# A change to a kernel

A Trainium2 kernel in raw Bass. Each change is traced through the code before it is run; then its result is given, and at the end why.

## The inputs

From the reference program:

~~~python
D_MODEL = 1024
BATCH = 1
SEQ = 256
DEPTH = 1
N_HEADS = 16
HEAD_DIM = 64
ATTN_WIDTH = N_HEADS * HEAD_DIM
MOBA_BLOCK = 256
MOBA_TOPK = 3
MOBA_QBLOCK = 32
SSD_EXPAND = 2
SSD_INNER = SSD_EXPAND * D_MODEL
SSD_HEAD_DIM = 64
SSD_HEADS = SSD_INNER // SSD_HEAD_DIM
SSD_GROUPS = 8
SSD_STATE = 128
SSD_CONV = 4
SSD_CHUNK = 256
SSD_GN = SSD_GROUPS * SSD_STATE
SSD_CONV_CH = SSD_INNER + 2 * SSD_GN
PEER_HEADS = 8
PEER_NKEYS = 128
PEER_EXPERTS = PEER_NKEYS * PEER_NKEYS
PEER_QDIM = 256
PEER_TOPK = 16
PEER_TBLOCK = 128
N_BRANCH = 2
EPS = 1e-6
IN_COLS = 3 * ATTN_WIDTH + SSD_INNER + SSD_CONV_CH + SSD_HEADS + N_BRANCH * D_MODEL
DEPTH_2 = 2
GRID_W = 64
CTX_LEN = 256
NA_HEADS = 8
NA_HEAD_DIM = 64
NA_WIDTH = NA_HEADS * NA_HEAD_DIM
NA_KH = 8
NA_KW = 16
HG_HEADS = 4
HG_KEY_DIM = 128
HG_VAL_DIM = 128
HG_KEY = HG_HEADS * HG_KEY_DIM
HG_VAL = HG_HEADS * HG_VAL_DIM
HG_CHUNK = 32
D_FF = 2816
CONV_W = 3
N_EVEN = (DEPTH_2 + 1) // 2
N_ODD = DEPTH_2 // 2
def setup_inputs(seed=0):
    out = dict(first_inputs(seed))
    for name, value in second_inputs(seed + 1).items():
        if name != "x":
            out[name + "_2"] = value
    return out
def setup_inputs(seed=0):
    import zlib
    import numpy as np
    out = dict(_drawn_inputs(seed))
    spreads = {}
    factors = {'norm1_g': 2.905,
     'q_norm_g': 8.0,
     'k_norm_g': 8.0,
     'conv_b': 3.471,
     'ssd_norm_g': 4.97,
     'norm2_g': 8.0,
     'ctx_2': 2.689,
     'norm_mix_w_2': 5.177,
     'norm_ffn_w_2': 6.795,
     'na_rpb_2': 8.0,
     'hg_lb_logits_2': 8.0,
     'hg_norm_w_2': 8.0,
     'od_conv_b_2': 64.0,
     'ffn_conv_b_2': 8.0,
     'final_norm_w_2': 8.149,
     'd_skip': 3.729}
    for name, (base, spread) in spreads.items():
        noise = np.random.default_rng([zlib.crc32(name.encode()), seed]).standard_normal(out[name].shape)
        drawn = base * np.exp(spread * noise) if base else spread * noise
        out[name] = __import__('jax').numpy.asarray(drawn.astype(out[name].dtype))
    for name, factor in factors.items():
        out[name] = (out[name] * factor).astype(out[name].dtype)
    return out
~~~

## The kernel

This version passes the check below. Parts that the changes do not touch are left out, as marked.

~~~python
import numpy as np
import concourse.bass as bass
from concourse import mybir
from contextlib import ExitStack
NRAW = 7
NSPLIT = 4
AHEAD = 3
PC = {}
def _columns():
    at = 0
    for name, n in [("norm1", 8), ("qg", 1), ("kg", 1), ("convw", 128), ("convb", 32), ("dtb", 1), ("alog", 1),
                    ("dskip", 16), ("ssdg", 16), ("norm2", 8), ("c", 16), ("adab", 96), ("nmix", 16),
# ... lines 13 to 27 left out
    def wait_ge(self, sem, n):
        if n > self.passed.get(id(sem), 0):
            self.passed[id(sem)] = n
            self.e.wait_ge(sem, n)
class Chain:
    def __init__(self, sem):
        self.sem, self.n = sem, 0
    def up(self):
        self.n += 1
        return self.sem
class Banks:
    def __init__(self, ps, S):
        self.ps, self.S = ps, S
        self.n, self.at, self.held, self.use, self.units = [0] * 8, 0, set(), {}, {}
    def take(self, key, ids=range(8)):
        while self.at % 8 not in ids or self.at % 8 in self.held:
            self.at += 1
        b = self.at % 8
        self.at += 1
        self.held.add(b)
        self.use[key] = (b, self.n[b])
        self.n[b] += 1
        return self.ps[b]
# ... lines 51 to 55 left out
    def full(self, key, units):
        b, _ = self.use[key]
        self.held.discard(b)
        self.units[key] = units
        return self.S[f"full{b}"]
    def is_full(self, key):
        b, n = self.use[key]
        return self.S[f"full{b}"], n + 1
    def empty(self, key):
        return self.S[f"empty{self.use[key][0]}"]
    def is_empty(self, key):
        b, n = self.use[key]
        return self.S[f"empty{b}"], n + 1
class Stream:
    def __init__(self, m, S):
        self.m, self.S = m, S
        self.units, self.at, self.rank, self.split, self.low = [], {}, {}, [], []
        self.kinds, self.nlow = "V", {"V": 0, "G": 0}
        self.done, self.free, self.nused, self.marks = {}, {}, 0, {}
    def add(self, key, w, at, c0, width, whole=False):
        i = len(self.units)
        self.units.append((w, at, c0, width))
        self.at[key] = i
        if not whole:
            kind = self.kinds[len(self.split) % len(self.kinds)]
            self.rank[i] = len(self.split)
            self.nlow[kind] += 1
            self.low.append((kind, self.nlow[kind]))
            self.split.append(i)
        return i
# ... lines 86 to 98 left out
    def used(self, i):
        self.nused += 1
        self.done[i] = (self.S["used"], self.nused)
        return self.S["used"]
def build(nc, D, out):
# ... lines 104 to 111 left out
    with es:
# ... lines 113 to 121 left out
        modc, mab, small = sb(es, "modc", [128, 2, 48, 2]), sb(es, "mab", [128, 5, 8]), sb(es, "small", [128, 64])
# ... lines 123 to 141 left out
        S = Sems(nc, es)
        B = Banks(ps, S)
        W = Stream(m, S)
        XA, XB, XC, XF = (xah, xal), (xbh, xbl), (xch, xcl), (xfh, xfl)
        def pc(name, i=0, n=1):
            return pcol[:, PC[name] + i:PC[name] + i + n]
        def view(t, off, a, b):
            return t[:, int(off * 256):int(off * 256) + a * b].rearrange("p (a b) -> p a b", b=b)
        def flat(x):
            return x.rearrange("p a b -> p (a b)")
        def pair(P):
            return P[:, :].rearrange("p (a b) -> p a b", b=256)
        def md(l, o, k, c=0):
            return modc[:, l, o + k, c:c + 1]
        ident, iota = cst[:, 0, :], cst[:, 1, :]
        eps, onesc, cc, g8, nA = small[:, 63:64], small[:, 62:63], small[:, 40:56], small[:, 0:1], small[0:32, 2:3]
        J1024, J256, J128, B64 = (J1[:, i, :] for i in range(4))
        K1024, K128 = J2[:, 0, :], J2[:, 2, :]
        xT, hbuf, sq1, sqo = view(ar1, 0, 8, 256), view(ar1, 8, 8, 256), view(ar1, 16, 8, 256), view(ar1, 34, 8, 256)
        acc1 = sc1[:, 5 * 256:7 * 256]
# ... lines 162 to 175 left out
        mix, gs = view(ar1, 18, 4, 512), view(ar1, 8, 4, 512)
        HA = view(arp, 0, 128, 256)
        pq, sco = view(arp, 64, 16, 256), arp[:, 80 * 256:96 * 256].rearrange("p (t s h k) -> p t s h k", t=2, s=2, h=8)
        accp = scp[:, 4 * 256:6 * 256]
# ... lines 180 to 199 left out
        xc, sqx, nbuf = view(ar2, 0, 8, 256), view(ar2, 8, 8, 256), view(ar2, 16, 8, 256)
        nq, nk_, nv = view(ar2, 92, 4, 256), view(ar2, 96, 4, 512), view(ar2, 16, 4, 512)
        hq, hv, hg = view(ar2, 0, 4, 256), view(ar2, 4, 4, 512), view(ar2, 12, 4, 256)
# ... lines 203 to 209 left out
        bias = view(ar2, 24, 16, 256)
        nS, nP = view(ar2, 80, 3, 512), view(ar2, 86, 3, 512)
        nT = [ar2[:, o * 256:o * 256 + 512] for o in (0, 2, 104)]
# ... lines 213 to 215 left out
        oT, sq4, hR = view(ar2, 40, 4, 256), view(ar2, 44, 4, 256), ar2[:, 72 * 256:76 * 256]
        acch, sqb = sc2[:, 2 * 256:4 * 256], view(sc2, 0, 8, 256)
        hb, accf = view(ar3, 1, 8, 256), ar3[:, 10 * 256:12 * 256]
# ... lines 219 to 224 left out
            return x.rearrange("p (c w) -> p c w", w=32)
# ... lines 226 to 246 stand in the diff
            return D[w][at, :, c0:c0 + width] if not isinstance(at, tuple) else D[w][at[0], at[1], :, c0:c0 + width]
        def weave(main, filler):
            for _ in main:
                next(filler, None)
            for _ in filler:
                pass
        def run(steps):
            for _ in steps:
# ... lines 255 to 261 stand in the diff
            return (S["norm_y"], 7 * NORMS.index(name) + k + 1) if k < 7 else B.is_empty((name, "row"))
        def beside(steps, other):
# ... lines 264 to 268 left out
        def pe(e):
            t = Eng(e)
            mm, tp = nc.tensor.matmul, nc.tensor.transpose
            LOW, HIGH = range(4), range(4, 8)
            def product(o, w0, w1, x0, x1, start, stop, skip=False):
                mm(o, w0, x0, start=start, stop=False, skip_group_check=skip)
                mm(o, w0, x1, start=False, stop=False, skip_group_check=skip)
                return mm(o, w1, x0, start=False, stop=stop, skip_group_check=skip)
            def unit(key, w, at, c0, width, cols):
                i = W.add(key, w, at, c0, width)
                t.wait_ge(*W.ready(i))
                return i, *(v.rearrange("p (k c) -> p k c", c=cols) for v in (W.hi(i), W.lo(i)))
            def take(key, ids=range(8)):
# ... lines 282 to 288 stand in the diff
                        n = min(8, nk - k)
                        i, hi, lo = unit((key, half, k), w, c + half, k * 128, n * 128, 128)
                        for q in range(n):
                            need(k + q)
                            last = product(P[:, half * 256:half * 256 + 256], hi[:, q, :], lo[:, q, :], x[0][:, k + q, :],
# ... lines 294 to 299 stand in the diff
                P = take(key)
                i, hi, lo = unit((key, 0), w, c, 0, 1024, 128)
                for half, x in enumerate(xs):
# ... lines 303 to 306 left out
                last.then_inc(B.full(key, len(W.units)), 1)
                W.done[i] = B.is_full(key)
            def rows(key, w, c0, xs, ids=range(8)):
                P = [take((key, n), ids) for n in range(len(xs))]
                for u in range(4):
                    i, hi, lo = unit((key, "w", u), w, 4 * c0 + u, 0, 1024, 512)
# ... lines 313 to 354 left out
            def modulation(stage, ids=range(8)):
                for l, c in MO[stage]:
                    for k in range(4):
                        W.add(("ada", l, c, k), "ada", (l, c), k * 1024, 1024, whole=True)
                        yield
                    P = take(("mod", l, c), ids)
                    t.wait_ge(S["ada"], 4 * (MODN[l, c] + 1))
                    for z in range(both(l, c)):
                        for a in range(4):
                            src = acc_of(stage, l, c) if z == 0 else accz
                            last = mm(P[:, 2 * a + z:2 * a + z + 1], src[:, a * 128:a * 128 + 128], onesc, start=True, stop=True)
                    last.then_inc(B.full(("mod", l, c), len(W.units)), 1)
                    yield
# ... lines 368 to 501 left out
                    next(gas_, None)
# ... lines 503 to 533 stand in the diff
                wk = W.raw(u)
                for tt in range(2):
                    for hf in range(2):
                        key = ("ks", s, tt, hf)
                        P = take(key, HIGH)
                        t.wait_ge(*B.is_empty(("pq", 7)))
# ... lines 540 to 546 left out
            def expert_in(key, i0):
                P = take(key)
                for half in range(2):
                    i, hi, lo = unit(("pu", i0 + half), "pu", i0 + half, 0, 1024, 128)
# ... lines 551 to 581 left out
            def expert_out(n):
                i, hi, lo = unit(("pv", n), "pv", n, 0, 1024, 1024)
                t.wait_ge(S["h_lo"], n + 1)
                for d in range(8):
                    c = slice(d * 128, d * 128 + 128)
                    o = Y[d // 2][:, (d % 2) * 256:(d % 2) * 256 + 256]
                    last = product(o, hi[:, 0, c], lo[:, 0, c], hh[:, n % 4, :], har[n // 32][:, n % 32, :], n == 0 and d % 2 == 0, n == 127,
                                   skip=True)
# ... lines 590 to 595 left out
            mo = modulation("pv", HIGH)
# ... lines 597 to 608 left out
            stat("l0", K1024, sqx, HIGH)
            def l0(k):
                t.wait_ge(*step_of("l0", "x", k))
# ... lines 612 to 634 stand in the diff
                    i = n % 3
                    t.wait_ge(S["n_diag"], n + 1)
                    for k in range(4):
                        last = mm(P[:, k * 128:k * 128 + 128], nP[:, i, k * 128:k * 128 + 128], nD[:, i, :], start=True, stop=True)
                    last.then_inc(B.full(("nt", n), len(W.units)), 1)
# ... lines 640 to 647 left out
                def valued(n):
# ... lines 649 to 651 left out
                    t.wait_ge(*B.is_empty(("nt", n)))
                    t.wait_ge(*B.is_empty(("nv", 3)))
                    for k in range(4):
                        last = mm(P[b0:b0 + 64, qt * 128:qt * 128 + 128], nv[:, k, h * 64:h * 64 + 64],
                                  nT[i][:, k * 128:k * 128 + 128], start=k == 0, stop=k == 3)
                    if n % 4 == 3:
# ... lines 658 to 671 stand in the diff
                for s, src in enumerate((KC, KD)):
                    for d in range(2):
                        for hf in range(2):
# ... lines 675 to 678 left out
                            last.then_inc(B.full(("kt", s, d, hf), len(W.units)), 1)
# ... lines 680 to 707 left out
                for n in range(8):
                    for d in range(2):
                        c = n if d == 0 else 7 - n
                        tt, r = c // 4, 32 * (c % 4)
                        if n < 7:
# ... lines 713 to 716 left out
                            last.then_inc(B.full(("sd", n, d), len(W.units)), 1)
                        t.wait_ge(*B.is_empty(("sd", n - 1, d) if n else ("s0", d)))
                        for h in range(4):
                            o = (h % 2) * 256 + 32 * c
                            last = mm(O[h // 2][:, o:o + 32], SS[:, d, n % 2, h, :], QE[:, d, h * 256 + 32 * c:h * 256 + 32 * c + 32],
                                      start=False, stop=n == 7 and d == 1, skip_group_check=True)
                            if n == 7 and d == 1 and h % 2:
                                last.then_inc(B.full(("o", h // 2), len(W.units)), 1)
# ... lines 725 to 757 stand in the diff
                def normed(k):
                    t.wait_ge(*step_of(f"f{l}", "x", k))
                first_tile(("up", l, 0), "ff_up", 44 * l, XA, normed)
                for i in range(1, 22):
                    tile(("up", l, i), "ff_up", 44 * l + 2 * i, 8, XA, normed)
                    if l == 0:
                        next(late, None)
# ... lines 765 to 771 stand in the diff
                t.wait_ge(*step_of("od", "x", k))
            for name in ("od_b", "od_c", "od_u"):
                for i in range(4):
# ... lines 775 to 781 stand in the diff
                tile(("oo", i), "od_out", 2 * i, 8, XF, convolved)
            ffn(1)
            stat("fin", K1024, sqb)
        def act(e):
# ... lines 786 to 789 left out
            def halves(n):
                while made[0] < len(W.split) and W.split[made[0]] < n:
                    s = made[0]
                    i = W.split[s]
                    a.wait_ge(*W.loaded(i))
                    if s >= NSPLIT:
                        a.wait_ge(*W.done[W.split[s - NSPLIT]])
                    put(W.hi(i), W.raw(i), ACT.Copy).then_inc(S["high"], 1)
                    made[0] += 1
            def bank(key):
                halves(B.units[key] + AHEAD)
                a.wait_ge(*B.is_full(key))
                return B[key]
            def square(name, k, x, sq):
                put(sq[:, k, :], x[:, k, :], ACT.Square).then_inc(S["norm_sq"], 1)
            def residual(name, i, key, x, sq):
                halves(B.units[key] + AHEAD)
                a.wait_ge(S["res"], RES[name] + i + 1)
                square(name, 2 * i, x, sq)
                a.wait_ge(*B.is_empty(key))
                square(name, 2 * i + 1, x, sq)
# ... lines 811 to 817 left out
            def shifted(name, k, buf, dst, add):
                a.wait_ge(*scaled_by(name, k))
                put(dst[0][:, k], buf[:, k], ACT.Identity, bias=add).then_inc(S["norm_h"], 1)
# ... lines 821 to 984 left out
            for n in range(TURNS):
                T = gated_tokens(n)
# ... lines 987 to 990 left out
                two = HA[:, 2 * n:2 * n + 2, :]
# ... lines 992 to 1008 left out
            for i in range(128):
                if i >= 4:
                    high(i)
                if CTX <= i < CTX + 8:
                    a.wait_ge(S["ld_xc"], 16)
                    square("nc", i - CTX, xc, sqx)
# ... lines 1015 to 1022 stand in the diff
            root("l0")
# ... lines 1024 to 1027 left out
            for i in range(2):
                P = bank(("eq", i))
                nc.scalar.mul(flat(nq[:, 2 * i:2 * i + 2, :]), P[:, :], 0.125).then_inc(B.empty(("eq", i)), 1)
# ... lines 1031 to 1055 left out
            def others():
# ... lines 1057 to 1066 left out
                for i in range(4):
                    P = bank(("ek", i))
                    put(nk_[:, i, :], P[:, :], ACT.Copy).then_inc(B.empty(("ek", i)), 1)
# ... lines 1070 to 1074 left out
            for n in range(4):
                P = bank(("nv", n))
                put(nv[:, n, :], P[:, :], ACT.Copy).then_inc(B.empty(("nv", n)), 1)
# ... lines 1078 to 1089 stand in the diff
                        a.wait_ge(S["n_max"], n + 1)
                        if n >= 3:
# ... lines 1092 to 1101 stand in the diff
                    for d in range(2):
                        for hf in range(2):
                            P = bank(("kt", s, d, hf))
                            if s:
                                a.wait_ge(*B.is_full(("kt", 0, 1, 1)))
                            put(flat(dst[:, d * 8 + hf * 4:d * 8 + hf * 4 + 4, :]), P[:, :], ACT.Copy).then_inc(
# ... lines 1108 to 1112 left out
                for d in range(2):
                    P = bank(("s0", d))
                    put(SS[:, d, 0].rearrange("p h v -> p (h v)"), P[:, :], ACT.Copy).then_inc(B.empty(("s0", d)), 1)
# ... lines 1116 to 1132 stand in the diff
                    put(flat(hg[:, 2 * i:2 * i + 2, :]), P[:, :], ACT.Silu).then_inc(B.empty(("hg", i)), 1)
                    yield
            na, hgr, hgt = neighbourhood(), recurrence(), hg_tiles()
            for n in range(40):
                next(na, None)
                next(hgr, None)
                if n in (10, 24):
                    next(hgt, None)
# ... lines 1141 to 1146 stand in the diff
            def ffn(l, after):
# ... lines 1148 to 1150 left out
                def gated(i):
                    y = fcv[:, i % 4, :]
                    a.wait_ge(S["g_cv"], 22 * l + i + 1)
                    put(y, y, ACT.Gelu, bias=pc("ffb", 22 * l + i)).then_inc(S["g_act"], 1)
# ... lines 1155 to 1185 left out
        def dve(e):
# ... lines 1187 to 1191 left out
            def lows(n):
                while made[0] < len(W.split) and W.split[made[0]] < n:
                    s = made[0]
                    i = W.split[s]
                    if W.low[s][0] == "V":
                        v.wait_ge(S["high"], s + 1)
                        tt_(W.lo(i), W.raw(i), W.hi(i).bitcast(f32), ALU.subtract).then_inc(S["lowV"], 1)
                    made[0] += 1
            def bank(key):
                lows(B.units[key] + AHEAD)
                v.wait_ge(*B.is_full(key))
                return B[key]
# ... lines 1204 to 1215 left out
            def shifted_lo(name, k, buf, dst, add):
                v.wait_ge(*step_of(name, "h", k))
                stt(dst[1][:, k], buf[:, k], add, dst[0][:, k].bitcast(f32), ALU.add, ALU.subtract).then_inc(S["norm_x"], 1)
# ... lines 1219 to 1225 left out
            def chunks_in(l, o):
                v.wait_ge(*B.is_empty(("mod", l, o // 4)))
                v.wait_ge(*B.is_empty(("mod", l, o // 4 + 1)))
# ... lines 1229 to 1239 left out
            def modulation(stage):
                v.wait_ge(S["cc"], 1)
                late = []
                def columns(l, c):
                    P, n2 = B[("mod", l, c)], both(l, c)
                    v.wait_ge(*B.is_full(("mod", l, c)))
                    tt_(modc[:, l, 4 * c:4 * c + 4, 0:n2], P[:, 0:8].rearrange("p (m c) -> p m c", c=2)[:, :, 0:n2],
                        pc("adab", 48 * l + 4 * c, 4).unsqueeze(2).to_broadcast([128, 4, n2]), ALU.add).then_inc(
                        B.empty(("mod", l, c)), 1)
                for l, c in MO[stage]:
                    n2, at, acc = both(l, c), [None, None], acc_of(stage, l, c)
                    for k in range(4):
# ... lines 1252 to 1254 left out
                        for kk in range(2):
                            for z in range(n2):
# ... lines 1257 to 1259 left out
                                if q == 0:
                                    if late and acc_of(stage, *late[0]) is acc:
                                        v.wait_ge(*B.is_full(("mod", *late[0])))
                                    ts(dst, wv[:, kk, :], by, None, ALU.mult).then_inc(step[0], 1)
                                else:
                                    v.wait_ge(*at[z])
                                    stt(dst, wv[:, kk, :], by, dst, ALU.mult, ALU.add).then_inc(step[0], 1)
                                at[z] = step
                        W.free[u] = (S["ada"], 4 * MODN[l, c] + k + 1)
# ... lines 1269 to 1278 stand in the diff
            fill(eps, 1e-6).then_inc(S["consts"], 1)
# ... lines 1280 to 1422 left out
                    next(gas_, None)
# ... lines 1424 to 1440 stand in the diff
                v.wait_ge(*B.is_empty(("so", i)))
                v.wait_ge(S["ga"], i + 1)
                tt_(mix[:, i, :], mix[:, i, :], flat(ya[:, 2 * i:2 * i + 2, :]), ALU.add).then_inc(S["mix"], 1)
                if i:
# ... lines 1445 to 1461 stand in the diff
                nc.vector.max(vals[:, 0:8], src).then_inc(own.up(), 1)
# ... lines 1463 to 1541 left out
            for n in range(TURNS):
                T = gated_tokens(n)
# ... lines 1544 to 1559 left out
                if T:
                    two = HA[:, 2 * n:2 * n + 2, 0:T]
                    v.wait_ge(S["u_gelu"], n - FIRST)
                    tt_(two, pair(B[("u", n)])[:, :, 0:T], two, ALU.mult).then_inc(B.empty(("u", n)), 1)
            mo = modulation("pv")
            v.wait_ge(*B.is_full(("gate", 63)))
            for i in range(128):
# ... lines 1567 to 1570 left out
                if i == CTX - 1:
                    gain(0, 0, 8, 0, "nmix", own.up())
                    gain(1, 0, 8, 1, "nmix", own.up())
# ... lines 1574 to 1585 stand in the diff
            for j in range(4):
                P = B[("y", j)]
                v.wait_ge(*B.is_full(("y", j)))
# ... lines 1589 to 1599 left out
            recip(oml, oml).then_inc(own.up(), 1)
# ... lines 1601 to 1605 left out
            fill(M2, 1.0)
# ... lines 1607 to 1619 stand in the diff
                v.wait_ge(*B.is_empty(("f", i)))
# ... lines 1621 to 1627 stand in the diff
                    bt = c32(W1)[:, :, 31:32]
# ... lines 1629 to 1665 left out
            def others():
# ... lines 1667 to 1669 left out
                for u in range(4):
                    lows(W.at[("hi", "w", u)] + 1 + AHEAD)
                    yield
# ... lines 1673 to 1692 stand in the diff
                        tt_(nS[:, i, 0:256], P[:, 0:256], bias[:, n, :], ALU.add)
                        copy(nS[:, i, 256:512], P[:, 256:512]).then_inc(B.empty(("ns", n)), 1)
# ... lines 1695 to 1711 stand in the diff
                for n in range(8):
                    yield
                v.wait_ge(*B.is_full(("kt", 1, 1, 1)))
                fill(flat(attT), 0.0).then_inc(own.up(), 1)
# ... lines 1716 to 1742 left out
                for q in range(2):
# ... lines 1744 to 1786 stand in the diff
                        stt(x2[:, k, :], P[:, a * 256:a * 256 + 256], md(l, o, k), x2[:, k, :], ALU.mult, ALU.add).then_inc(
                            B.empty(keys[i]) if a else S["res"], 1)
            residual([("eo", i) for i in range(4)], 0, 16)
            late = modulation("ff")
            def ffn(l, after):
                norm_shifted(f"f{l}", x2, lambda k: mab[:, 2 + 2 * l, k:k + 1], hb, XA, l, 24)
                def gated(i):
# ... lines 1794 to 1798 left out
                for i in range(22):
# ... lines 1800 to 1803 left out
                    stt(y[:, 1:256], P[:, 0:255], pc("ffw", 66 * l + i), y[:, 1:256], ALU.mult, ALU.add).then_inc(own.up(), 1)
                    v.wait_ge(own.sem, own.n)
                    stt(y[:, 0:255], P[:, 1:256], pc("ffw", 66 * l + 44 + i), y[:, 0:255], ALU.mult, ALU.add).then_inc(S["g_cv"], 1)
                    if i:
                        gated(i - 1)
# ... lines 1809 to 1823 stand in the diff
                tt_(cu[:, 2 * i:2 * i + 2, 1:257], pair(P), ogc[:, 2 * i:2 * i + 2, :], ALU.mult).then_inc(B.empty(("od_u", i)), 1)
                v.wait_ge(*B.is_empty(("od_u", i)))
                for k in (2 * i, 2 * i + 1):
                    y = oyc[:, k, :]
                    ts(y, cu[:, k, 1:257], pc("odw", 8 + k), pc("odb", k), ALU.mult, ALU.add).then_inc(own.up(), 1)
                    v.wait_ge(own.sem, own.n)
                    stt(y, cu[:, k, 0:256], pc("odw", k), y, ALU.mult, ALU.add).then_inc(own.up(), 1)
# ... lines 1831 to 1844 left out
        def pool(e):
            p = Eng(e)
            made = [0]
            def lows(n):
                while made[0] < len(W.split) and W.split[made[0]] < n:
                    s = made[0]
                    i = W.split[s]
                    if W.low[s][0] == "G":
                        p.wait_ge(S["high"], s + 1)
                        nc.gpsimd.tensor_tensor(W.lo(i), W.raw(i), W.hi(i).bitcast(f32), ALU.subtract).then_inc(S["lowG"], 1)
                    made[0] += 1
# ... lines 1856 to 1958 left out
    up = [i["ffn_w_up_2"][l].reshape(1024, 2, 22, 128).transpose(0, 2, 1, 3).reshape(1024, 5632) for l in range(2)]
# ... lines 1960 to 1964 left out
    def put(name, a):
        a = np.asarray(a)
        p[0:a.shape[0], PC[name]:PC[name] + a.shape[1]] = a
# ... lines 1968 to 2029 left out
~~~

## The check

Each version is built for the chip and then run in the instruction-level simulator with its race detector on. The run must end, and the outputs must be finite and agree with the reference within bounds. A version can fail by a data race, a semaphore race, a deadlock, NaN or inf, wrong values, a read of memory that it has not written, or a refusal by the build. The simulator fills memory that was never written with NaN and refuses most reads of bytes that still belong to an earlier tile.

## Change 1, to the kernel above

~~~diff
--- before.py
+++ after.py
@@ -226,21 +226,19 @@
         def both(l, c):
             return 2 if l == 0 and c < 4 else 1
         CHUNKS = [(1, c) for c in range(12)] + [(0, c) for c in range(12)]
-        MO = {"so": CHUNKS[:2], "pq": CHUNKS[2:4], "pv": [(0, c) for c in (0, 4, 1, 5, 2, 6, 3, 7)], "ev": CHUNKS[20:],
-              "hg": CHUNKS[4:8], "ff": CHUNKS[8:12]}
-        MODN = {lc: n for n, lc in enumerate(MO["so"] + MO["pq"] + MO["pv"] + MO["ev"] + MO["hg"] + MO["ff"])}
-        ACCS = {"so": acc1, "pq": accp, "pv": accp, "ev": acch, "hg": acch, "ff": accf}
+        MO = {"so": CHUNKS[:4], "pv": [(0, c) for c in (0, 4, 1, 5, 2, 6, 3, 7, 8, 9, 10, 11)], "ff": CHUNKS[4:12]}
+        MODN = {lc: n for n, lc in enumerate(MO["so"] + MO["pv"] + MO["ff"])}
+        ACCS = {"so": acc1, "pv": accp, "ff": accf}
         def acc_of(stage, l, c):
             return accq if stage == "pv" and both(l, c) == 2 else ACCS[stage]
         FIRST, TURNS = 29, 64
         def gates_in(n):
             return [g for g in (2 * (n - FIRST), 2 * (n - FIRST) + 1) if 0 <= g < 64]
-        STEPS, at = set(), 0
-        for chunk in MO["pv"]:
-            for _ in range(5):
-                STEPS.add(at)
-                at += 3 if both(*chunk) == 2 else 2
-        CTX = 95
+        STEPS, CTX, at = set(), 80, 0
+        for n, chunk in enumerate(MO["pv"]):
+            blocks = 13 if both(*chunk) == 2 else 8 if n < 8 else 10
+            STEPS.update(at + blocks * q // 5 for q in range(5))
+            at += blocks
         def gated_tokens(n):
             return min(max(8 * (n - FIRST), 0), 256)
         def src_of(w, at, c0, width):
@@ -255,7 +253,7 @@
                 pass
         NORMS = ["n1", "n2", "nc", "l0", "f0", "od", "f1", "fin"]
         RES = {"n2": 0, "l0": 4, "f0": 8, "od": 12, "f1": 16, "fin": 20}
-        root2, rstd = small[:, 36:38], small[:, 38:40]
+        root2, rstd, root8, rstd8 = small[:, 36:38], small[:, 38:40], small[:, 4:12], small[:, 12:20]
         def step_of(name, what, k):
             return S["norm_" + what], 8 * NORMS.index(name) + k + 1
         def scaled_by(name, k):
@@ -282,7 +280,7 @@
                 P = B.take(key, ids)
                 t.wait_ge(*B.before(key))
                 return P
-            def tile(key, w, c, nk, x, need, ids=range(8)):
+            def tile(key, w, c, nk, x, need, ids=range(8), between=iter(())):
                 P = take(key, ids)
                 for half in range(2):
                     for k in range(0, nk, 8):
@@ -294,6 +292,8 @@
                                            x[1][:, k + q, :], k + q == 0, k + q == nk - 1)
                         if half == 0 or k + n < nk:
                             last.then_inc(W.used(i), 1)
+                        if half == 0:
+                            next(between, None)
                 last.then_inc(B.full(key, len(W.units)), 1)
                 W.done[i] = B.is_full(key)
             def tile2(key, w, c, xs, need):
@@ -503,31 +503,27 @@
             run(groups)
             run(zs)
             run(gas_)
-            mo = modulation("so")
             for i in range(4):
-                next(mo, None)
                 tile(("gs", i), "w_gs", 2 * i, 8, XA, had)
+            mo = modulation("so", HIGH)
             def group(k):
                 t.wait_ge(S["y_x"], k + 1)
             for i in range(4):
-                next(mo, None)
-                tile(("so", i), "w_so", 2 * i, 16, XB, group)
+                tile(("so", i), "w_so", 2 * i, 16, XB, group, between=mo)
             def mixed(k):
                 t.wait_ge(S["mix_x"], k // 2 + 1)
             for i in range(4):
-                next(mo, None)
-                tile(("out", i), "w_out", 2 * i, 8, XA, mixed)
+                tile(("out", i), "w_out", 2 * i, 8, XA, mixed, between=mo)
             W.mark("spill")
             stat("n2", J1024, sqo)
             def n2(k):
                 t.wait_ge(*step_of("n2", "x", k))
-            mo = modulation("pq", HIGH)
             for i in range(8):
-                next(mo, None)
                 if i == 0:
                     first_tile(("pq", 0), "w_pq", 0, XA, n2, HIGH)
+                    next(mo, None)
                 else:
-                    tile(("pq", i), "w_pq", 2 * i, 8, XA, n2, HIGH)
+                    tile(("pq", i), "w_pq", 2 * i, 8, XA, n2, HIGH, mo)
             run(mo)
             for s in range(2):
                 u = W.add(("keys", s), "keys", s, 0, 1024, whole=True)
@@ -612,23 +608,18 @@
             def l0c(k):
                 t.wait_ge(*step_of("l0", "x", k))
                 t.wait_ge(*step_of("nc", "x", 7))
-            mo = modulation("ev")
             first_tile(("eq", 0), "ev_q", 0, XA, l0)
             tile(("eq", 1), "ev_q", 2, 8, XA, l0)
-            next(mo, None)
             for i in range(2):
                 tile(("hq", i), "ev_hq", 2 * i, 8, XA, l0)
-                next(mo, None)
             for i in range(8):
                 tile2(("f", i), "ev_f", i, (XA, XC), l0c)
-                next(mo, None)
             x4 = [tuple(x[:, :, tt * 128:tt * 128 + 128] for x in XX) for XX in (XA, XC) for tt in range(2)]
             run(rows("hi", "ev_i", 0, x4))
             for i in range(4):
                 tile2(("ek", i), "ev_k", i, (XA, XC), l0c)
-                next(mo, None)
             W.mark("bias")
-            weave(rows("nv", "ev_v", 0, x4), mo)
+            run(rows("nv", "ev_v", 0, x4))
             def neighbourhood():
                 def turned(n):
                     P = take(("nt", n))
@@ -658,14 +649,14 @@
                         last.then_inc(B.full(("nav", n // 4), len(W.units)), 1)
                     else:
                         last.then_inc(S["n_part"], 1)
-                for n in range(18):
-                    if 1 <= n <= 16:
-                        turned(n - 1)
+                for n in range(19):
                     if n < 16:
                         scored(n)
-                    yield
-                    if n >= 2:
-                        valued(n - 2)
+                    if 2 <= n < 18:
+                        turned(n - 2)
+                    yield
+                    if n >= 3:
+                        valued(n - 3)
                     yield
             def recurrence():
                 t.wait_ge(S["decays"], 2)
@@ -725,33 +716,57 @@
                         if n < 7 or d == 0:
                             last.then_inc(S["o_part"], 1)
                         yield
-                yield
-                for q in range(2):
-                    P = take(("os", q))
-                    t.wait_ge(S["o_sq"], 1)
-                    mm(P[:, :], K128, flat(sq4[:, 2 * q:2 * q + 2, :]), start=True, stop=True).then_inc(
-                        B.full(("os", q), len(W.units)), 1)
-                    yield
             def hg_tiles():
                 for i in range(2):
                     tile(("hg", i), "ev_hg", 2 * i, 8, XA, had)
                     yield
-            na, hgr, hgt, mo = neighbourhood(), recurrence(), hg_tiles(), modulation("hg")
+            na, hgr, hgt = neighbourhood(), recurrence(), hg_tiles()
             for n in range(40):
                 next(na, None)
                 next(hgr, None)
                 if n in (10, 24):
                     next(hgt, None)
-                if n % 2:
-                    next(mo, None)
             run(na)
             run(hgt)
             run(hgr)
-            run(mo)
             def cat(k):
                 t.wait_ge(*(B.is_empty(("nav", k)) if k < 4 else (S["cat_h"], k - 3)))
+            def mixer_out(i, part):
+                P = B[("eo", i)] if part else take(("eo", i))
+                for half in range(2):
+                    u, hi, lo = unit(("eo", i, half, part), "ev_out", 2 * i + half, 512 * part, 512, 128)
+                    for q in range(4):
+                        k = 4 * part + q
+                        cat(k)
+                        last = product(P[:, half * 256:half * 256 + 256], hi[:, q, :], lo[:, q, :], XC[0][:, k, :], XC[1][:, k, :],
+                                       k == 0 and half == 0, k == 7, skip=True)
+                    if part == 0 or half == 0:
+                        last.then_inc(W.used(u), 1)
+                if part:
+                    last.then_inc(B.full(("eo", i), len(W.units)), 1)
+                    W.done[u] = B.is_full(("eo", i))
+                else:
+                    B.units[("eo", i, 0)] = len(W.units)
+            mixer_out(0, 0)
+            mixer_out(1, 0)
+            P = take("head_stat")
+            for h in range(4):
+                t.wait_ge(S["o_sq"], h // 2 + 1)
+                for tt in range(2):
+                    last = mm(P[:, 2 * h + tt:2 * h + tt + 1], sq4[:, h, tt * 128:tt * 128 + 128], K128[:, 0:1],
+                              start=h == 0 and tt == 0, stop=h == 3, skip_group_check=True)
+            last.then_inc(B.full("head_stat", len(W.units)), 1)
+            mixer_out(2, 0)
+            for q in range(2):
+                P = take(("os", q))
+                t.wait_ge(S["rstd8"], 1)
+                for a in range(4):
+                    last = mm(P[:, a * 128:a * 128 + 128], rstd8[:, 4 * q + a:4 * q + a + 1].to_broadcast([128, 128]), ident,
+                              start=True, stop=True)
+                last.then_inc(B.full(("os", q), len(W.units)), 1)
+            mixer_out(3, 0)
             for i in range(4):
-                tile(("eo", i), "ev_out", 2 * i, 8, XC, cat)
+                mixer_out(i, 1)
             late = modulation("ff")
             def ffn(l):
                 stat(f"f{l}", K1024, sqb)
@@ -765,7 +780,7 @@
                 def gated(k):
                     t.wait_ge(S["g_x"], 22 * l + k + 1)
                 for i in range(4):
-                    tile(("down", l, i), "ff_down", 8 * l + 2 * i, 22, XF, gated)
+                    tile(("down", l, i), "ff_down", 8 * l + 2 * i, 22, XF, gated, between=late)
             ffn(0)
             stat("od", K1024, sqb)
             def od(k):
@@ -775,7 +790,7 @@
                     if name == "od_b" and i == 0:
                         first_tile((name, 0), name, 0, XA, od)
                     else:
-                        tile((name, i), name, 2 * i, 8, XA, od)
+                        tile((name, i), name, 2 * i, 8, XA, od, between=late)
             def convolved(k):
                 t.wait_ge(S["oy_x"], k + 1)
             for i in range(4):
@@ -1015,8 +1030,9 @@
                 if i == CTX + 12:
                     root("nc")
                     a.wait_ge(*B.is_empty(("mod", 0, 1)))
-                if CTX + 20 <= i < CTX + 28:
-                    shifted("nc", i - CTX - 20, nbuf, XC, md(0, 0, i - CTX - 20, 1))
+                k, odd = divmod(i - CTX - 19, 2)
+                if 0 <= k < 8 and odd:
+                    shifted("nc", k, nbuf, XC, md(0, 0, k, 1))
             halves(W.at[("pv", 127)] + 1 + AHEAD)
             for j in range(4):
                 residual("l0", j, ("y", j), x2, sqx)
@@ -1078,12 +1094,16 @@
             def n_valued(n):
                 return B.is_full(("nav", n // 4)) if n % 4 == 3 else (S["n_part"], n + 1 - (n + 1) // 4)
             def neighbourhood():
-                for n in range(18):
-                    if 1 <= n <= 16:
-                        P = bank(("nt", n - 1))
-                        if n >= 4:
-                            a.wait_ge(*n_valued(n - 4))
-                        put(nT[(n - 1) % 3], P[:, :], ACT.Copy).then_inc(B.empty(("nt", n - 1)), 1)
+                for n in range(20):
+                    if n >= 4 and n % 4 == 3:
+                        j = (n - 4) // 4
+                        P = bank(("nav", j))
+                        put(XC[0][:, j], P[:, 0:256], ACT.Copy).then_inc(S["cat_nh"], 1)
+                    if 2 <= n < 18:
+                        P = bank(("nt", n - 2))
+                        if n >= 5:
+                            a.wait_ge(*n_valued(n - 5))
+                        put(nT[(n - 2) % 3], P[:, :], ACT.Copy).then_inc(B.empty(("nt", n - 2)), 1)
                     if n < 16:
                         i = n % 3
                         halves(B.units[("ns", n)] + AHEAD)
@@ -1092,10 +1112,6 @@
                             a.wait_ge(*B.is_full(("nt", n - 3)))
                         put(nP[:, i, :], nS[:, i, :], ACT.Exp, bias=nst[:, i, 0:1], accum_out=nst[:, i, 1:2]).then_inc(S["n_exp"], 1)
                     yield
-                    if n >= 2 and (n - 2) % 4 == 3:
-                        j = (n - 2) // 4
-                        P = bank(("nav", j))
-                        put(XC[0][:, j], P[:, 0:256], ACT.Copy).then_inc(S["cat_nh"], 1)
                     yield
             def recurrence():
                 for s, dst in enumerate((kct, kdt)):
@@ -1116,17 +1132,6 @@
                     yield
                 for n in range(17):
                     yield
-                a.wait_ge(*B.is_empty(("o", 0)))
-                a.wait_ge(*B.is_empty(("o", 1)))
-                put(sq4, oT, ACT.Square).then_inc(S["o_sq"], 1)
-                yield
-                for q in range(2):
-                    P = bank(("os", q))
-                    put(hR[:, 512 * q:512 * q + 512], P[:, :], ACT.Sqrt, bias=eps).then_inc(B.empty(("os", q)), 1)
-                    for h in (2 * q, 2 * q + 1):
-                        a.wait_ge(S["og"], h + 1)
-                        put(XC[0][:, 4 + h], oT[:, h, :], ACT.Copy).then_inc(S["cat_hh"], 1)
-                    yield
             def hg_tiles():
                 for i in range(2):
                     P = bank(("hg", i))
@@ -1141,6 +1146,17 @@
             run(na)
             run(hgt)
             run(hgr)
+            for q in range(2):
+                two = slice(2 * q, 2 * q + 2)
+                halves(B.units[("eo", 0, 0)] + AHEAD)
+                a.wait_ge(*B.is_empty(("o", q)))
+                put(sq4[:, two], oT[:, two], ACT.Square).then_inc(S["o_sq"], 1)
+            P = bank("head_stat")
+            put(root8, P[:, 0:8], ACT.Sqrt, bias=eps).then_inc(B.empty("head_stat"), 1)
+            halves(B.units[("eo", 3, 0)] + AHEAD)
+            for h in range(4):
+                a.wait_ge(S["og"], h + 1)
+                put(XC[0][:, 4 + h], oT[:, h, :], ACT.Copy).then_inc(S["cat_hh"], 1)
             a.wait_ge(S["gains"], 1)
             for i in range(4):
                 residual("f0", i, ("eo", i), x2, sqb)
@@ -1269,10 +1285,7 @@
                         if k == 1 and late:
                             columns(*late.pop())
                         yield
-                    if stage == "hg":
-                        columns(l, c)
-                    else:
-                        late.append((l, c))
+                    late.append((l, c))
                     yield
                 for l, c in late:
                     columns(l, c)
@@ -1424,17 +1437,20 @@
             run(groups)
             run(zs)
             run(gas_)
+            for i in range(4):
+                lows(B.units[("gs", i)] + AHEAD)
             mo = modulation("so")
-            for i in range(4):
-                next(mo, None)
-                lows(B.units[("gs", i)] + AHEAD)
+            def beside_units(key, nk):
+                for k in range(0, nk, 8):
+                    lows(W.at[key, 0, k] + 1 + AHEAD)
+                    next(mo, None)
             mix_pair = [mix[:, i, :].rearrange("p (a b) -> p a b", b=256) for i in range(4)]
             def mixed_lo(i):
                 two = slice(2 * i, 2 * i + 2)
                 v.wait_ge(S["mix_h"], i + 1)
                 tt_(XA[1][:, two], mix_pair[i], XA[0][:, two].bitcast(f32), ALU.subtract).then_inc(S["mix_x"], 1)
             for i in range(4):
-                next(mo, None)
+                beside_units(("so", i), 16)
                 P = bank(("so", i))
                 v.wait_ge(*B.is_empty(("gs", i)))
                 tt_(mix[:, i, :], P[:, :], gs[:, i, :], ALU.mult).then_inc(B.empty(("so", i)), 1)
@@ -1445,17 +1461,15 @@
                     mixed_lo(i - 1)
             mixed_lo(3)
             for i in range(4):
-                next(mo, None)
+                beside_units(("out", i), 8)
                 P = bank(("out", i))
                 for a in range(2):
                     k = 2 * i + a
                     tt_(xT[:, k, :], P[:, a * 256:a * 256 + 256], xT[:, k, :], ALU.add).then_inc(
                         B.empty(("out", i)) if a else S["res"], 1)
-            run(mo)
             norm("n2", xT, lambda k: pc("norm2", k), hbuf, XA)
-            mo = modulation("pq")
             for i in range(8):
-                next(mo, None)
+                beside_units(("pq", i), 8)
                 lows(B.units[("pq", i)] + AHEAD)
             run(mo)
             def top16(src, work, vals, idx):
@@ -1574,12 +1588,11 @@
                     chunks_in(0, 0)
                 if i == CTX + 13:
                     rms("nc")
-                if CTX + 19 <= i < CTX + 27:
-                    k = i - CTX - 19
+                k, odd = divmod(i - CTX - 19, 2)
+                if 0 <= k < 8 and not odd:
                     scaled("nc", k, xc, mab[:, 1, k:k + 1], nbuf)
-                if CTX + 22 <= i < CTX + 30:
-                    k = i - CTX - 22
-                    shifted_lo("nc", k, nbuf, XC, md(0, 0, k, 1))
+                if 0 <= k - 1 < 8 and odd:
+                    shifted_lo("nc", k - 1, nbuf, XC, md(0, 0, k - 1, 1))
             run(mo)
             lows(W.at[("pv", 127)] + 1 + AHEAD)
             v.wait_ge(S["ld_x2"], 16)
@@ -1607,13 +1620,10 @@
             v.wait_ge(own.sem, own.n)
             fill(M1.rearrange("p (c w) -> p c w", w=32)[:, :, 0:1], 0.0).then_inc(own.up(), 1)
             v.wait_ge(own.sem, own.n)
-            mo = modulation("ev")
             for i in range(2):
                 lows(B.units[("eq", i)] + AHEAD)
-            next(mo, None)
             for i in range(2):
                 lows(B.units[("hq", i)] + AHEAD)
-                next(mo, None)
             def forget(i):
                 d, k1 = i // 4, kk[:, i // 4, i % 4, :]
                 lows(B.units[("f", i)] + AHEAD)
@@ -1621,7 +1631,6 @@
                 ts(lf[:, d, i % 4, :], k1, oml[:, i:i + 1], lb[:, i:i + 1], ALU.mult, ALU.add).then_inc(own.up(), 1)
                 v.wait_ge(own.sem, own.n)
                 ts(k1, lf[:, d, i % 4, :], -1.0, 1.0, ALU.mult, ALU.add).then_inc(S["lf"], 1)
-                next(mo, None)
             def decays():
                 for d in range(2):
                     L, K = lf[:, d, :, 0:256], kk[:, d, :, 0:256]
@@ -1673,20 +1682,20 @@
                 yield
                 for i in range(4):
                     lows(B.units[("ek", i)] + AHEAD)
-                    next(mo, None)
                     yield
             for i in range(4):
                 forget(i)
             weave(decays(), others())
-            for u in range(4):
-                lows(W.at[("nv", "w", u)] + 1 + AHEAD)
-                next(mo, None)
-            run(mo)
             gain(2, 0, 32, 0, "nffn", own.up())
             lows(B.units[("nv", 3)] + AHEAD)
             def neighbourhood():
-                for n in range(18):
+                for n in range(20):
                     i = n % 3
+                    if n >= 4 and n % 4 == 3:
+                        j = (n - 4) // 4
+                        v.wait_ge(S["cat_nh"], j + 1)
+                        tt_(XC[1][:, j], B[("nav", j)][:, 0:256], XC[0][:, j].bitcast(f32), ALU.subtract).then_inc(
+                            B.empty(("nav", j)), 1)
                     if n < 16:
                         P = bank(("ns", n))
                         v.wait_ge(S["ld_bi"], 16)
@@ -1695,17 +1704,13 @@
                         v.wait_ge(*B.is_empty(("ns", n)))
                         nc.vector.tensor_reduce(nst[:, i, 0:1], nS[:, i, :], X, ALU.max, negate=True).then_inc(S["n_max"], 1)
                     yield
-                    if n >= 2 and (n - 2) % 4 == 3:
-                        j = (n - 2) // 4
-                        v.wait_ge(S["cat_nh"], j + 1)
-                        tt_(XC[1][:, j], B[("nav", j)][:, 0:256], XC[0][:, j].bitcast(f32), ALU.subtract).then_inc(
-                            B.empty(("nav", j)), 1)
-                    if n < 16:
-                        v.wait_ge(S["n_exp"], n + 1)
+                    if 1 <= n <= 16:
+                        i = (n - 1) % 3
+                        v.wait_ge(S["n_exp"], n)
                         recip(nst[:, i, 2:3], nst[:, i, 1:2]).then_inc(own.up(), 1)
                         v.wait_ge(own.sem, own.n)
-                        if n >= 3:
-                            v.wait_ge(*B.is_full(("nt", n - 3)))
+                        if n >= 4:
+                            v.wait_ge(*B.is_full(("nt", n - 4)))
                         ts(nD[:, i, :], ident, nst[:, i, 2:3], None, ALU.mult).then_inc(S["n_diag"], 1)
                     yield
             def recurrence():
@@ -1744,43 +1749,48 @@
                     v.wait_ge(*B.is_full(("o", q)))
                     copy(flat(oT[:, 2 * q:2 * q + 2, :]), B[("o", q)][:, :]).then_inc(B.empty(("o", q)), 1)
                 yield
-                for q in range(2):
-                    r = hR[:, 512 * q:512 * q + 512]
-                    lows(B.units[("os", q)] + AHEAD)
-                    v.wait_ge(*B.is_empty(("os", q)))
-                    recip(r, r).then_inc(own.up(), 1)
-                    for h in (2 * q, 2 * q + 1):
-                        v.wait_ge(own.sem, own.n)
-                        stt(oT[:, h, :], oT[:, h, :], pc("hgn", h), r[:, 256 * (h % 2):256 * (h % 2) + 256], ALU.mult,
-                            ALU.mult).then_inc(own.up(), 1)
-                        v.wait_ge(own.sem, own.n)
-                        v.wait_ge(*B.is_empty(("hg", h // 2)))
-                        tt_(oT[:, h, :], oT[:, h, :], hg[:, h, :], ALU.mult).then_inc(S["og"], 1)
-                    for h in (2 * q, 2 * q + 1):
-                        v.wait_ge(S["cat_hh"], h + 1)
-                        tt_(XC[1][:, 4 + h], oT[:, h, :], XC[0][:, 4 + h].bitcast(f32), ALU.subtract).then_inc(S["cat_h"], 1)
-                    yield
             def hg_tiles():
                 for i in range(2):
                     lows(B.units[("hg", i)] + AHEAD)
                     yield
-            na, hgr, hgt, mo = neighbourhood(), recurrence(), hg_tiles(), modulation("hg")
+            def cat_lo(h):
+                v.wait_ge(S["cat_hh"], h + 1)
+                tt_(XC[1][:, 4 + h], oT[:, h, :], XC[0][:, 4 + h].bitcast(f32), ALU.subtract).then_inc(S["cat_h"], 1)
+            na, hgr, hgt = neighbourhood(), recurrence(), hg_tiles()
             for n in range(40):
                 next(na, None)
                 next(hgr, None)
                 if n in (10, 24):
                     next(hgt, None)
-                if n % 2:
-                    next(mo, None)
             run(na)
             run(hgt)
             run(hgr)
-            run(mo)
+            lows(B.units[("eo", 1, 0)] + AHEAD)
+            for q in range(2):
+                two = slice(2 * q, 2 * q + 2)
+                v.wait_ge(S["o_sq"], q + 1)
+                v.wait_ge(*B.is_empty(("hg", q)))
+                tt_(oT[:, two], oT[:, two], hg[:, two], ALU.mult).then_inc(S["o_gate"], 1)
+            v.wait_ge(*B.is_empty("head_stat"))
+            recip(rstd8, root8).then_inc(S["rstd8"], 1)
+            lows(B.units[("eo", 3, 0)] + AHEAD)
+            for h in range(4):
+                v.wait_ge(S["o_gate"], h // 2 + 1)
+                v.wait_ge(*B.is_full(("os", h // 2)))
+                stt(oT[:, h, :], oT[:, h, :], pc("hgn", h), B[("os", h // 2)][:, 256 * (h % 2):256 * (h % 2) + 256], ALU.mult,
+                    ALU.mult).then_inc(S["og"], 1)
+                if h:
+                    cat_lo(h - 1)
+            cat_lo(3)
             gain(3, 1, 8, 0, "nmix", S["gains"])
             v.wait_ge(S["gains"], 1)
-            def residual(keys, l, o):
-                chunks_in(l, o)
+            def residual(keys, l, o, beside=()):
                 for i in range(4):
+                    for k in beside:
+                        lows(W.at[keys[i], 0, k] + 1 + AHEAD)
+                        next(late, None)
+                    if i == 0:
+                        chunks_in(l, o)
                     P = bank(keys[i])
                     for a in range(2):
                         k = 2 * i + a
@@ -1809,15 +1819,18 @@
                     if l == 0 and i:
                         next(late, None)
                 gated(21)
-                run(late)
-                residual([("down", l, i) for i in range(4)], l, 40)
+                residual([("down", l, i) for i in range(4)], l, 40, range(0, 22, 8))
             ffn(0, "od")
             norm_shifted("od", x2, lambda k: mab[:, 3, k:k + 1], hb, XA, 1, 0)
             fill(cu, 0.0).then_inc(own.up(), 1)
             v.wait_ge(own.sem, own.n)
             for name in ("od_b", "od_c"):
                 for i in range(4):
+                    if name == "od_c" or i:
+                        lows(W.at[(name, i), 0, 0] + 1 + AHEAD)
+                        next(late, None)
                     lows(B.units[(name, i)] + AHEAD)
+            run(late)
             for i in range(4):
                 P = bank(("od_u", i))
                 v.wait_ge(*B.is_empty(("od_c", i)))
~~~

### Trace

**Step 1. Hunks in order.**
- Setup: `MO`, `MODN`, `ACCS` become three stages (so 4 chunks, pv 12, ff 8). `STEPS` is recomputed and `CTX` goes from 95 to 80.
- `small`: new `root8` (columns 4:12) and `rstd8` (12:20).
- PE `tile`: new `between` generator, advanced after each unit of half 0.
- PE so/out/pq: one `mo` on HIGH banks. The ev and hg modulations go.
- PE `neighbourhood`: `turned` and `valued` are one turn later.
- PE recurrence loses its `os` part. New: `mixer_out`, `head_stat`, and `os` built from `rstd8`.
- PE down/od: `between=late`.
- ACT: nc shift on alternate turns; neighbourhood reordered; `os` evacuation removed; squares, `root8` and head copies added after the weave.
- DVE: modulation without the hg case; `beside_units`; alternate nc turns; reordered neighbourhood; head gating and `cat_lo`; `residual(..., beside)`; `late` drained in od.

**Step 2. Do the modulation steps pair up?**
One chunk is five steps on each engine: four `yield`s over k and one after.
- so: PE advances 2 per `so` tile (8), 1 per `out` tile (4), 1 per `pq` tile (8), 20 in all. `beside_units` gives 8+4+8 = 20.
- ff: 8 chunks are 40 steps. PE gives 21 (up) + 12 (down: k = 0, 8, 16 over four tiles) + up to 11 (od). DVE gives 21+12+7 = 40, then `run(late)`.
- First trip: PE waits `S["ada"]` for 4 at step 5; DVE has made four by step 4. Columns of chunk 0 come at DVE step 7, after PE step 5.

The counts agree. Whether `first_tile` registers `(("pq",0),0,0)`, and whether `acc1` or `accf` overlaps later scratch, stands in lines left out.

**Step 3. pv steps and CTX.**
Blocks are 13, 8, 13, 8, 13, 8, 13, 8, 10, 10, 10, 10, a sum of 124, below 128. The last step is at 114+8 = 122. Chunk (0,3) spans 63 to 76. Its columns run at k==1 of the next chunk, i = 76 + 8//5 = 77. `if i == CTX - 1` is 79, so `gain(1, 0, 8, 1, ...)` comes after its columns. For nc, `scaled(0)` is at i=99, ACT `shifted(0)` at 100, `shifted_lo(0)` at 102, and the last `shifted_lo(7)` at 116. These orders hold; the load of `xc` is in lines left out.

**Step 4. Neighbourhood, can a slot be overwritten early?**
Middle trip n=7.
- PE: `scored(7)`, `turned(5)`, `valued(4)`.
- `turned(5)` waits `n_diag` 6. DVE makes diagonal 5 at its turn 6 after `v.wait_ge(S["n_exp"], n)` = 6.
- ACT copies nt 5 into `nT[2]` after `n_valued(2)`, and writes `nP[1]` after nt 4 is full.
- DVE's `nD[0]` for 6 waits for nt 3 full.
- nav 0 is full at PE turn 6 and copied by ACT at turn 7 before DVE waits `cat_nh` 1.
- Last trip: nav 3 becomes full at PE turn 18 and is read at ACT turn 19.

Each of these reuses has its own wait.

**Step 5. `mixer_out` accumulation over a split.**
Part 0 starts with `k == 0 and half == 0`, clearing the bank's bits. Half 1 starts without the flag and overwrites, since its columns' bits are clear; part 1 adds. The Trainium skill's PSUM page states this rule: the flag clears the whole bank's bits, and an unflagged matmul overwrites where the bit is clear. Bank `eo` i stays in `held` until its part 1, so no other key takes it. The sum is right.

**Step 6. `head_stat` and `os` values.**
`P[:, 2h+tt]` holds, per token, the sum over v of the square times `K128[:, 0:1]`. ACT takes the root, DVE the reciprocal after `B.is_empty("head_stat")`. Then `rstd8` column 4q+a, broadcast as stationary against `ident`, yields `rstd8[n]` on every row at columns a*128. With h = 2q + a//2 and tt = a%2, the read `256 * (h % 2)` lines up. DVE takes one PSUM operand in the `stt`, which is legal.

**Step 7. Is there a cycle around the head chain itself?**
ACT squares after `is_empty(("o", q))`. DVE gates `oT` after `o_sq` q+1. PE needs `o_sq`, then `rstd8`, made by DVE after `lows(B.units[("eo", 1, 0)] + AHEAD)`, which reaches eo2's two units, so `mixer_out(2, 0)` runs. `mixer_out(3, 0)` gets its lows after the reciprocal. ACT's `halves(B.units[("eo", 3, 0)] + AHEAD)` needs only part 0 units done. No cycle here.

**Step 8. Who empties the `os` banks?**
The removed ACT line was `put(hR[...], P[:, :], ACT.Sqrt, bias=eps).then_inc(B.empty(("os", q)), 1)`, with the DVE wait `v.wait_ge(*B.is_empty(("os", q)))`. The new reader is
`stt(oT[:, h, :], ..., B[("os", h // 2)][...], ALU.mult, ALU.mult).then_inc(S["og"], 1)`.
It increments `og` only. The following ACT copy increments `cat_hh`, and `cat_lo` increments `cat_h`. `head_stat` has its `B.empty("head_stat")`; neither `("os", 0)` nor `("os", 1)` has any in the new lines.

Does that matter? PE still does `take(("os", q))`, and `take` does `self.n[b] += 1`. `is_empty` returns `S[f"empty{b}"], n + 1`, so the semaphore must rise once per use. The PE helper waits `t.wait_ge(*B.before(key))` after each take. The body of `before` is left out, but its role fits the printed counting: n earlier uses emptied.

**Step 9. Following the count.**
Let eo0 take bank b. Ignoring which banks are skipped, the takes go eo1 b+1, `head_stat` b+2, eo2 b+3, os0 b+4, os1 b+5, eo3 b+6. If os0 is use number N of its bank, the empties reach N and stop. After eo's part 1 all are released by `full`. The f0 statistics and the `up` tiles with their `mod` takes rotate over all eight banks, so within a few takes bank b+4 is taken as use N+1. `before` then asks for N+1 while the semaphore holds N. The only increments to come on it belong to that later use, after PE has filled it. PE stands; ACT and DVE stand on that key's full.

Even if `before` were looser, a reader waiting on `is_empty` for use N+1 would ask N+2, with N+1 reachable, and stand as well.

**Step 10. Weighing.**
The modulation schedule, the delayed neighbourhood and the split accumulation hold in the printed lines. The hidden scratch layout could add only a possible fault. The lost increment on both `os` banks is met on every schedule and stops PE in the first feed-forward, before any output. The forecast is a deadlock.

Verdict before the run: it deadlocks (chance of passing: 4 in 100).

### Result

The version deadlocked.

~~~text
DeadlockException: Deadlock detected!
simulate(): machine quiescent with 12 timeline(s) still parked — deadlock:
  Core 0: PE waits for ACT, ACT waits for PE.
  Core 0: PE is stuck at I-13255 (EventSemaphore, just before kernel.py:272): s_empty1 (Sem105) is 47 and must be >= 48. ACT I-20564 (Activation, kernel.py:1192) would add 1, but comes 206 instructions after I-20217, where ACT is stuck; 9 more instructions would add to it.
  Core 0: ACT is stuck at I-20217 (Activation, kernel.py:1179): s_full1 (Sem107) is 48 and must be >= 49. PE I-13304 (Matmult, kernel.py:274) would add 1, but comes 48 instructions after I-13255, where PE is stuck; 9 more instructions would add to it.
  Core 0: SP is stuck at I-27146 (DMACopy, kernel.py:1915): s_used (Sem111) is 292 and must be >= 293. PE I-13279 (Matmult, kernel.py:274) would add 1,
~~~

## Why change 1 failed

Another version passed the same check. Against the failing version:

~~~diff
--- before.py
+++ after.py
@@ -1155,7 +1155,7 @@
             put(root8, P[:, 0:8], ACT.Sqrt, bias=eps).then_inc(B.empty("head_stat"), 1)
             halves(B.units[("eo", 3, 0)] + AHEAD)
             for h in range(4):
-                a.wait_ge(S["og"], h + 1)
+                a.wait_ge(*(B.is_empty(("os", h // 2)) if h % 2 else (S["og"], h // 2 + 1)))
                 put(XC[0][:, 4 + h], oT[:, h, :], ACT.Copy).then_inc(S["cat_hh"], 1)
             a.wait_ge(S["gains"], 1)
             for i in range(4):
@@ -1778,7 +1778,7 @@
                 v.wait_ge(S["o_gate"], h // 2 + 1)
                 v.wait_ge(*B.is_full(("os", h // 2)))
                 stt(oT[:, h, :], oT[:, h, :], pc("hgn", h), B[("os", h // 2)][:, 256 * (h % 2):256 * (h % 2) + 256], ALU.mult,
-                    ALU.mult).then_inc(S["og"], 1)
+                    ALU.mult).then_inc(B.empty(("os", h // 2)) if h % 2 else S["og"], 1)
                 if h:
                     cat_lo(h - 1)
             cat_lo(3)
~~~

Every PSUM take in the printed code must be matched by one increment of its bank's empty semaphore. Change 1 removed the old reader of the `os` banks, `put(hR[...], P[:, :], ACT.Sqrt, bias=eps).then_inc(B.empty(("os", q)), 1)`. The new reader is the DVE `stt(oT[:, h, :], ..., B[("os", h // 2)][...], ...)`, which ends in `.then_inc(S["og"], 1)`, so neither `os` use is ever counted as emptied, while `take` still does `self.n[b] += 1`.

The message fits this: `s_full1` is 48 and `s_empty1` 47, one short. PE needs 48 to take bank 1 again; ACT waits for `s_full1` 49, which only PE's later matmul would give. SP waits on `s_used` behind PE. Bank 1 is likely that of `("os", 0)`; the message does not name the key.

The repair sends the odd-`h` `stt` to `B.empty(("os", h // 2))` and lets ACT wait on `B.is_empty(("os", h // 2))` there and on `og` for even `h`. It restores one increment per use, after the second read of the bank, so it cures the fault.

The rule comes from the code's own counting and the message. A chip would wait on the same semaphores for ever and hang (not run).

The trace in hindsight. Steps 8 and 9 decided it: no `B.empty` on the `os` keys, and the next use of the bank asks N+1 while it holds N. The message shows this with N = 47. One sentence of step 7 is false: with `AHEAD = 3`, `lows(B.units[("eo", 1, 0)] + AHEAD)` reaches the first unit of `mixer_out(3, 0)` too, so only its second unit is left to the `lows` call after the reciprocal. The conclusion of step 7, no cycle there, stands.

Recounted and holding: 20 `so` steps on each engine, 21+12+7 = 40 on DVE, 124 pv blocks, step 122, turns 99, 100, 102 and 116, and the neighbourhood indices.

Step 9's "ACT and DVE stand on that key's full" is shown for ACT only. The role of `before` in step 8 was read from a left-out body; the result settles it, since PE asked for exactly one more. Scratch overlap and `first_tile` registration rested on left-out lines; the repaired version passing settles them for the simulator only.

To carry over. When a change moves the reader of a counted PSUM bank to another engine or instruction, check that the new last read still increments that bank's empty semaphore, once per take, because, where no engine waits for that key's `is_empty`, a missing count stops the producer only when the bank comes round again.
